# A change to a kernel

A Trainium2 kernel in raw Bass. Each change is traced through the code before it is run; then its result is given, and at the end why.

## The inputs

From the reference program:

~~~python
D_MODEL = 1024
BATCH = 1
SEQ = 1024
DEPTH = 1
DEC_BATCH = 8
DEC_SEQ = 8
PAST_LEN = 4096
PAGE_SIZE = 128
N_HEADS = 8
HEAD_DIM = 64
N_KV_HEADS = 2
GROUP = N_HEADS // N_KV_HEADS
ATTN_DIM = N_HEADS * HEAD_DIM
KV_DIM = N_KV_HEADS * HEAD_DIM
N_IDX_HEADS = 4
IDX_DIM = 64
TOPK_MAX = 256
CONV_DIM = D_MODEL - ATTN_DIM
CONV_WIDTH = 3
MIX_DIM = ATTN_DIM + CONV_DIM
D_FF = 2816
PLE_DIM = 256
ROPE_THETA = 10000.0
RMS_EPS = 1e-6
Q_BLOCK = 128
_SPLITS = (ATTN_DIM, KV_DIM, KV_DIM, N_IDX_HEADS * IDX_DIM, IDX_DIM, N_IDX_HEADS, CONV_DIM, CONV_DIM, CONV_DIM)
PROJ_DIM = ATTN_DIM + 2 * KV_DIM + N_IDX_HEADS * IDX_DIM + IDX_DIM + N_IDX_HEADS + 3 * CONV_DIM
kernel_name = 'hybrid_dsa_shortconv_macaron_step'
_drawn_inputs = setup_inputs
def setup_inputs(seed: int = 0) -> dict:
    key = jax.random.key(seed)
    ks = jax.random.split(key, 32)
    f32 = jnp.float32
    n_pages = PAST_LEN // PAGE_SIZE
    n_pool = (DEC_BATCH * n_pages * 5) // 4
    def nrm(k, shape, scale):
        return jax.random.normal(k, shape, f32) * scale
    def gain(k, shape):
        return 1.0 + 0.05 * jax.random.normal(k, shape, f32)
    page_table = jax.random.permutation(ks[0], n_pool)[:DEC_BATCH * n_pages].reshape(DEC_BATCH, n_pages).astype(jnp.int32)
    return {
        'x_prompt': nrm(ks[1], (BATCH, SEQ, D_MODEL), 1.0),
        'x_sample': nrm(ks[2], (DEC_BATCH, DEC_SEQ, D_MODEL), 1.0),
        'cache_k': nrm(ks[3], (DEPTH, n_pool, PAGE_SIZE, N_KV_HEADS, HEAD_DIM), 1.0),
        'cache_v': nrm(ks[4], (DEPTH, n_pool, PAGE_SIZE, N_KV_HEADS, HEAD_DIM), 1.0),
        'cache_idx_k': nrm(ks[5], (DEPTH, n_pool, PAGE_SIZE, IDX_DIM), 1.0),
        'state_conv': nrm(ks[6], (DEPTH, DEC_BATCH, CONV_WIDTH - 1, CONV_DIM), 1.0),
        'page_table': page_table,
        'p_prompt': nrm(ks[7], (DEPTH, BATCH, SEQ, PLE_DIM), 1.0),
        'p_sample': nrm(ks[8], (DEPTH, DEC_BATCH, DEC_SEQ, PLE_DIM), 1.0),
        'g_ffn1': gain(ks[9], (DEPTH, D_MODEL)),
        'w1_gate': nrm(ks[10], (DEPTH, D_MODEL, D_FF), D_MODEL ** -0.5),
        'w1_up': nrm(ks[11], (DEPTH, D_MODEL, D_FF), D_MODEL ** -0.5),
        'w1_down': nrm(ks[12], (DEPTH, D_FF, D_MODEL), D_FF ** -0.5),
        'g_mix': gain(ks[13], (DEPTH, D_MODEL)),
        'w_in': nrm(ks[14], (DEPTH, D_MODEL, PROJ_DIM), D_MODEL ** -0.5),
        'conv_w': nrm(ks[15], (DEPTH, CONV_WIDTH, CONV_DIM), CONV_WIDTH ** -0.5),
        'w_out': nrm(ks[16], (DEPTH, MIX_DIM, D_MODEL), MIX_DIM ** -0.5),
        'g_ffn2': gain(ks[17], (DEPTH, D_MODEL)),
        'w2_gate': nrm(ks[18], (DEPTH, D_MODEL, D_FF), D_MODEL ** -0.5),
        'w2_up': nrm(ks[19], (DEPTH, D_MODEL, D_FF), D_MODEL ** -0.5),
        'w2_down': nrm(ks[20], (DEPTH, D_FF, D_MODEL), D_FF ** -0.5),
        'g_ple': gain(ks[21], (DEPTH, D_MODEL)),
        'w_ple_gate': nrm(ks[22], (DEPTH, D_MODEL, D_MODEL), D_MODEL ** -0.5),
        'w_ple_proj': nrm(ks[23], (DEPTH, PLE_DIM, D_MODEL), PLE_DIM ** -0.5),
        'g_final': gain(ks[24], (D_MODEL,)),
    }
def setup_inputs(seed=0):
    import zlib
    import numpy as np
    out = dict(_drawn_inputs(seed))
    spreads = {}
    factors = {'g_ffn2': 3.735, 'g_ple': 7.362}
    for name, (base, spread) in spreads.items():
        noise = np.random.default_rng([zlib.crc32(name.encode()), seed]).standard_normal(out[name].shape)
        drawn = base * np.exp(spread * noise) if base else spread * noise
        out[name] = __import__('jax').numpy.asarray(drawn.astype(out[name].dtype))
    for name, factor in factors.items():
        out[name] = (out[name] * factor).astype(out[name].dtype)
    return out
~~~

## The kernel

This version passes the check below. Parts that the changes do not touch are left out, as marked.

~~~python
import numpy as np
import concourse.bass as bass
from concourse import mybir
from contextlib import ExitStack
f32, f32r, bf16, i32 = mybir.dt.float32, mybir.dt.float32r, mybir.dt.bfloat16, mybir.dt.int32
ALU, ACT, AX = mybir.AluOpType, mybir.ActivationFunctionType, mybir.AxisListType
D, FF = 1024, 2816
SEQ, NB, DT = 1024, 8, 8
T = SEQ + NB * DT
KT, FT = D // 128, FF // 128
PAIRS = FT // 2
PAST, PAGE = 4096, 128
PAGES = PAST // PAGE
NPOOL = NB * PAGES * 5 // 4
TOPK = 256
HALF = PAST // 2
HW = HALF + DT
NS = PAST + DT
CH = [(0, 364), (364, 362), (726, 362)]
N_IN, N_OUT, N_PLE = 21, 8, 8
T_K, T_Q, T_V, T_CONV = 3, 4, 8, 9
NEG = -3.0e38
STRUCK = -3.3e38
# ... lines 24 to 64 left out
def program(nc, x_in, consts_in, ident_in, sel_in, wg_in, ptab_in, rope_in, w_gu, w_d, w_ring, w_pp,
            idx_pages, kv_pages, p_in, y_out, k_out, v_out, ik_out, conv_out, x_spill, idx_flat):
    ctx = ExitStack()
    with ctx:
        def at(name, shape, dt, offset):
            return nc.alloc_sbuf_tensor_at(name, shape, dt, offset=16512 + offset)
        def sem(name):
            return ctx.enter_context(nc.semaphore(name))
# ... lines 73 to 76 left out
        ident = at("ident", [128, 2, 128], f32, 832)
        tri = ident[:, 1, :]
        sel = at("sel", [128, NB, 64], bf16, 1856)
        conv_st = at("conv_st", [128, 4, NB, 2], f32, 2880)
        iw = at("iw", [128, 9, 4], f32, 3136)
        conv_new = at("conv_new", [128, 4, 18], f32, 3296)
        ptab = at("ptab", [1, NB * PAGES], i32, 3584)
        mx = at("mx", [128, 2], f32, 4640)
        nb = at("nb", [128, 2], f32, 4672)
# ... lines 86 to 92 stand in the diff
        x = at("x", [128, KT, T], f32, 6144)
        convf = at("convf", [128, 4, T], f32, 6144)
        tb = [at(f"tb{i}", [128, T], f32, 23552 + 4352 * i) for i in range(4)]
        attn = at("attn", [128, 4, T], f32, 23552)
        xn_hi = at("xn_hi", [128, KT, T], f32r, 40960)
# ... lines 98 to 134 left out
        keep = at("keep", [128, 6], i32, 4704)
        thr = at("thr", [128, 6], i32, 4736)
        cand = at("cand", [128, 6], i32, 4768)
        bit_i = at("bit_i", [128, 6], i32, 4896)
        ties = at("ties", [128, 1024], mybir.dt.float16, 207616)
        iqbd = at("iqbd", [128, 4, 64], f32, 209664)
        ikn = at("ikn", [128, 4, DT], f32, 210688)
        Wm = at("Wm", [128, 2, 64], f32, 210816)
        WT = at("WT", [128, 2, 128], f32, 211328)
        kn = at("kn", [128, NB * DT], f32, 212352)
        idxp = [at(f"idxp{s}", [128, 4, 512], f32, 40960 + 8192 * s) for s in range(2)]
        R = [at(f"R{s}", [128, 2, 512], f32, 57344 + 4096 * s) for s in range(2)]
        S0 = at("S0", [128, HW], f32, 65536)
# ... lines 148 to 158 stand in the diff
        PTa = [at(f"PTa{s}", [128, PAGES + 1, 64], f32, 73792 + 8448 * s) for s in range(2)]
        kv = [at(f"kv{s}", [128, PAGES, 256], f32, 110592 + 32768 * s) for s in range(3)]
        pe_raw = at("pe_raw", [128, 2, T], f32, 152576)
        pe_hi = at("pe_hi", [128, 2, T], f32r, 135168)
        pe_lo = at("pe_lo", [128, 2, T], f32r, 143872)
# ... lines 164 to 167 left out
        ps = ctx.enter_context(nc.psum_tensor("ps", [128, 8, 512], f32))
# ... lines 169 to 174 left out
        x_loaded = [sem(f"x_loaded{c}") for c in range(3)]
        consts_loaded, sel_loaded, sel_ready, memset_done = sem("consts_loaded"), sem("sel_loaded"), sem("sel_ready"), sem("memset_done")
        sq_done, ssq_done, sums_done, rms_done, recip_done = sem("sq_done"), sem("ssq_done"), sem("sums_done"), sem("rms_done"), sem("recip_done")
        diag_done, spread_done, xnf_done, xn_hi_done = sem("diag_done"), sem("spread_done"), sem("xnf_done"), sem("xn_hi_done")
        xn_pool, xn_dve = sem("xn_pool"), sem("xn_dve")
        F = []
        for f in range(2):
            F.append({n: sem(f"ffn{f}_{n}") for n in (
                "gu_loaded", "d_loaded", "gu_hi_done", "gu_ready", "d_hi_done", "d_ready", "gate_done", "up_done",
                "silu_done", "hmul_done", "h_hi_done", "h_ready", "down_done", "acc_done")})
        idx_gathered, x_spilled, rope_loaded = sem("idx_gathered"), sem("x_spilled"), sem("rope_loaded")
        wi_loaded = [sem(f"wi_loaded{s}") for s in range(2)]
# ... lines 187 to 193 stand in the diff
        v_t, v_copied = sem("v_t"), sem("v_copied")
# ... lines 195 to 201 stand in the diff
        s_mm, s_evac, s_mx, s_nb, s_exp, s_ri, s_norm = sem("s_mm"), sem("s_evac"), sem("s_mx"), sem("s_nb"), sem("s_exp"), sem("s_ri"), sem("s_norm")
        s_tr, s_pt, s_pv, s_o = sem("s_tr"), sem("s_pt"), sem("s_pv"), sem("s_o")
        x_back, mix_hi, mixa_ready, mixc_ready, wo_added = [sem(f"x_back{j}") for j in range(4)], sem("mix_hi"), sem("mixa_ready"), sem("mixc_ready"), sem("wo_added")
        pe_loaded, pe_hi_done, pe_ready = sem("pe_loaded"), sem("pe_hi_done"), sem("pe_ready")
        pp_loaded = [sem(f"pp_loaded{s}") for s in range(2)]
        pp_hi_done, pp_ready = sem("pp_hi_done"), sem("pp_ready")
        pg_done, pj_done, sig_done, pmul_done, ple_done = sem("pg_done"), sem("pj_done"), sem("sig_done"), sem("pmul_done"), sem("ple_done")
        stored = sem("stored")
        y_stored = sem("y_stored")
        def wait(eng, s, v):
            if v > 0:
                eng.wait_ge(s, v)
# ... lines 214 to 224 left out
        def add_square(eng, k, c, m):
# ... lines 226 to 230 left out
            wait(eng, ssq_done, done - 1)
            eng.tensor_tensor(ssq[:, o:o + n], (sq[k][0] if m == 1 else ssq)[:, o:o + n], sq[k][m][:, o:o + n], ALU.add).then_inc(ssq_done, 1)
# ... lines 233 to 237 left out
        def _(sp):
            sp.dma_start(x[:, :, 0:CH[0][1]], x_in[:, :, 0:CH[0][1]]).then_inc(x_loaded[0], 16)
            for dst, src in ((consts[:, :], consts_in), (ident[:, :, :], ident_in), (ptab[:, :], ptab_in),
# ... lines 241 to 246 left out
            def gather(i, j):
                for r, page in enumerate(page_numbers(i * PAGES + j)):
# ... lines 249 to 266 left out
            def ring_load(w):
                wait(sp, wi_ready, w - 1)
# ... lines 269 to 277 left out
            for w in range(2, N_IN):
                ring_load(w)
            sp.wait_ge(rope_pool, 1)
# ... lines 281 to 283 left out
            sp.wait_ge(z_free, 3 * T_V + 3)
            sp.dma_start(v_out, vT[:, :]).then_inc(stored, 16)
            sp.wait_ge(z_done, 3 * N_IN)
            sp.wait_ge(idx_gathered, 16 * NB * PAGES)
            def idx_load(kc):
                wait(sp, si_mm, 2 * (kc - 1))
# ... lines 290 to 293 left out
            def kv_load(b):
                with sp.Fori(0, PAGES // 8) as j:
                    for r, page in enumerate(page_numbers(j * 8 + b * PAGES)):
                        sp.dma_start(kv[b % 3][:, bass.ds(j * 8 + r, 1), :], kv_pages[bass.ds(page, 1)].rearrange("o p n -> p o n")).then_inc(kv_loaded[b % 3], 16)
            sp.wait_ge(rope_pool, 5)
            kv_load(0)
            sp.wait_ge(conv_done, 4)
# ... lines 301 to 306 stand in the diff
                kv_load(b)
            sp.wait_ge(s_pv, NB - 1)
            ring_load(N_IN)
            ring_load(N_IN + 1)
            sp.wait_ge(x_spilled, 48)
# ... lines 312 to 315 left out
            for w in range(N_IN + 2, N_IN + N_OUT):
                ring_load(w)
            sp.wait_ge(wi_ready, N_IN + N_OUT)
# ... lines 319 to 321 left out
            ring_load(N_IN + N_OUT)
            ring_load(N_IN + N_OUT + 1)
# ... lines 324 to 326 left out
            for m in range(N_PLE):
                wait(sp, pp_ready, m - 1)
                sp.dma_start(pp_raw[m % 2][:, :, :], w_pp[m]).then_inc(pp_loaded[m % 2], 16)
                if m + 2 < N_PLE:
                    ring_load(N_IN + N_OUT + m + 2)
# ... lines 332 to 337 left out
        def _(pool):
# ... lines 339 to 349 left out
            def ffn(f):
                s_ = F[f]
                pool.drain().then_inc(s_["gu_ready"], 1)
                pool.drain().then_inc(s_["d_ready"], 1)
                def split_gu(i, s):
                    pool.wait_ge(s_["gu_loaded"], i * 32 + 16 * (s + 1))
                    pool.wait_ge(s_["up_done"], i * 6 + (3 * s + 1))
                    nc.gpsimd.tensor_tensor(gu_hi[s][:, :, :, :], raw_gu[:, :, :, :], zero[:, :].unsqueeze(2).unsqueeze(3).to_broadcast([128, 2, KT, 128]), ALU.add).then_inc(s_["gu_hi_done"], 1)
                    pool.wait_ge(s_["gu_hi_done"], i * 2 + (s + 1))
                    nc.gpsimd.tensor_tensor(gu_lo[s][:, :, :, :], raw_gu[:, :, :, :], gu_hi[s][:, :, :, :].bitcast(f32), ALU.subtract).then_inc(s_["gu_ready"], 1)
                def split_d(i):
                    pool.wait_ge(s_["down_done"], i * 24 + W_READY)
                    for s in range(2):
                        pool.wait_ge(s_["d_loaded"], i * 32 + 16 * (s + 1))
                        nc.gpsimd.tensor_tensor(d_hi[:, s, :], raw_d[:, :], zero[:, :].to_broadcast([128, D]), ALU.add).then_inc(s_["d_hi_done"], 1)
# ... lines 365 to 368 left out
                if f == 1:
                    pool.wait_ge(z_done, 3 * (N_IN + N_OUT))
# ... lines 371 to 377 left out
            def ring_lo(w):
                pool.wait_ge(wi_hi_done, w + 1)
                nc.gpsimd.tensor_tensor(wi_lo[w % 2][:, :, :], wraw[w % 2][:, :, :], wi_hi[w % 2][:, :, :].bitcast(f32), ALU.subtract).then_inc(wi_ready, 1)
            ffn(0)
            ring_lo(0)
            norm(1, ffn_tail())
            nc.gpsimd.memset(iqbd[:, :, :], 0.0).then_inc(prep_zero, 1)
            for w in range(1, 5):
                ring_lo(w)
            def step(ins, s, count):
                count[0] += 1
                ins.then_inc(s, 1)
                pool.wait_ge(s, count[0])
# ... lines 391 to 396 stand in the diff
                    pool.wait_ge(z_free, 3 * t + 3)
                    if t == T_K:
                        pool.wait_ge(rope_loaded, 16)
                    g.tensor_tensor(z[:, :], z[:, :], rope[:, 0, :], ALU.mult)
                    step(g.tensor_tensor(zs[:, :], zs[:, :], rope[:, 1, :], ALU.mult), rope_pstep, rsteps)
                    g.tensor_tensor(dst, z[:, :], zs[:, :], ALU.add).then_inc(rope_pool, 1)
# ... lines 403 to 409 stand in the diff
                    st = lambda ins: step(ins, conv_step, csteps)
                    pool.wait_ge(z_free, 3 * t + 3)
                    st(g.tensor_tensor(u[:, :], u[:, :], a[:, :], ALU.mult))
                    g.tensor_copy(conv_new[:, j, 0:2], u[:, SEQ - 2:SEQ])
                    g.tensor_copy(conv_new[:, j, 2:18].rearrange("p (b t) -> p b t", t=2), us(u)[:, :, DT - 2:DT])
                    for lag in (1, 2):
                        g.tensor_scalar(cstmp[:, lag - 1, :, :], conv_st[:, j, :, :], tap(j, 2 - lag), None, ALU.mult)
                    g.tensor_scalar(yb[:, :], u[:, :], tap(j, 2), None, ALU.mult)
                    for lag in (1, 2):
                        st(g.tensor_scalar(a[:, :], u[:, :], tap(j, 2 - lag), None, ALU.mult))
# ... lines 420 to 428 stand in the diff
            pool.wait_ge(qbd_zero, 1)
            pool.wait_ge(rope_pool, 5)
            for gg in range(4):
                for n in range(2):
                    last = g.tensor_copy(qbd[64 * n:64 * n + 64, :, 32 * n + 8 * gg:32 * n + 8 * gg + 8],
# ... lines 434 to 443 stand in the diff
                g.tensor_tensor(xn_lo[:, 4:8, o:o + n], convf[:, :, o:o + n], xn_hi[:, 4:8, o:o + n].bitcast(f32), ALU.subtract).then_inc(mixc_ready, 1)
            ring_lo(N_IN + 1)
            for w in range(N_IN + 2, N_IN + N_OUT):
                ring_lo(w)
            ffn(1)
            ring_lo(N_IN + N_OUT)
# ... lines 450 to 452 left out
            for m in range(N_PLE):
                if m:
                    ring_lo(N_IN + N_OUT + m)
# ... lines 456 to 458 left out
        def _(act):
# ... lines 460 to 491 left out
            def ring_hi(w):
                act.wait_ge(wi_loaded[w % 2], 16 * (w // 2 + 1))
                if w in (0, N_IN + N_OUT):
                    act.wait_ge(F[w // N_IN]["up_done"], 4 + 6 * PAIRS)
                elif w < N_IN + N_OUT:
                    wait(act, z_done, 3 * (w - 1))
                else:
                    wait(act, pg_done, 3 * (w - 1 - N_IN - N_OUT))
                A(wi_hi[w % 2][:, :, :], wraw[w % 2][:, :, :], ACT.Copy).then_inc(wi_hi_done, 1)
            def evac(t):
                for c, (o, n) in enumerate(CH):
                    act.wait_ge(z_done, 3 * t + c + 1)
                    z = ps[:, (3 * t + c) % 6, 0:n]
                    if t < T_V:
                        dst, swp = (tb[0], tb[1]) if t % 2 == 0 else (tb[2], tb[3])
                        if c == 0:
# ... lines 508 to 510 left out
                            elif t <= 4:
                                wait(act, rope_dve, t - 1)
                            else:
                                act.wait_ge(rope_pool, t - 4)
# ... lines 515 to 521 left out
                            src = (32 * (q ^ 1)) % (64 if t == 2 else 128)
                            last = A(swp[32 * q:32 * q + 32, o:o + n], z[src:src + 32], ACT.Copy)
                        last.then_inc(z_free, 1)
                    elif t == T_V:
                        A(vT[:, o:o + n], z, ACT.Copy).then_inc(z_free, 1)
                    else:
# ... lines 528 to 534 stand in the diff
                o, n = CH[c]
                act.dma_start(x[:, :, o:o + n], x_in[:, :, o:o + n]).then_inc(x_loaded[c], 16)
            norm(0, first_norm(), "down")
            ffn(0)
            ring_hi(0)
            norm(1, ffn_tail(), "down")
# ... lines 541 to 548 left out
            for b in range(2, 8):
                for h in range(4):
                    for o in range(0, 128 * (b + 1), 512):
                        n = min(512, 128 * (b + 1) - o)
                        act.wait_ge(idx_mm, q + 1)
                        wait(act, idx_acc, q - 1)
                        A(rl[:, q % 2, 0:n], ps[:, 6 + q % 2, 0:n], ACT.Relu).then_inc(idx_relu, 1)
                        q += 1
            for t in range(3, N_IN):
                evac(t)
                if t + 2 < N_IN:
# ... lines 560 to 564 left out
            for i in range(2):
                act.wait_ge(v_t, 3 + i)
                A(vn[:, 4 * i:4 * i + 4, :].rearrange("p a b -> p (a b)"), ps[0:DT, 6 + i, :], ACT.Copy).then_inc(v_copied, 1)
            for kc in range(9):
                n = 512 if kc < 8 else DT
                for gr in range(2):
                    act.wait_ge(si_mm, 2 * kc + gr + 1)
                    if gr == 0:
                        wait(act, si_w, kc - 1)
                    A(R[kc % 2][:, gr, 0:n], ps[:, 2 * (kc % 2) + gr, 0:n], ACT.Relu).then_inc(si_relu, 1)
                act.wait_ge(si_w, kc + 1)
                half, o = (kc // 4, (kc % 4) * 512) if kc < 8 else (1, HALF)
                A(S0[64 * half:64 * half + 64, o:o + n], ps[64 * half:64 * half + 64, 4 + kc % 2, 0:n], ACT.Copy).then_inc(si_evac, 1)
            G = 0
            def pt_evac(u, G):
                nblk = u // 8 + 1
                for o in range(0, nblk, 4):
                    k = min(4, nblk - o)
                    act.wait_ge(tr_done, G + 1)
                    if o == 0:
                        wait(act, pv_done, u - 1)
                    A(PT[u % 2][:, o:o + k, :].rearrange("p a b -> p (a b)"), ps[:, 4 + G % 2, 0:128 * k], ACT.Copy).then_inc(pt_done, 1)
                    G += 1
                return G
            for u in range(65):
                if u < 64:
                    n = 128 * (u // 8 + 1)
                    act.wait_ge(nb_done, u + 1)
                    A(Sx[u % 2][:, 0:n], Sx[u % 2][:, 0:n], ACT.Exp, bias=nb[:, u % 2:u % 2 + 1], scale=0.125,
                      accum_out=rs[:, u % 2:u % 2 + 1]).then_inc(exp_done, 1)
                if u >= 1:
                    G = pt_evac(u - 1, G)
            for b in range(NB + 1):
                if b < NB:
                    act.wait_ge(s_nb, b + 1)
                    A(Sa[b % 2][:, :], Sa[b % 2][:, :], ACT.Exp, bias=nb[0:64, b % 2:b % 2 + 1], scale=0.125,
                      accum_out=rs[0:64, b % 2:b % 2 + 1]).then_inc(s_exp, 1)
                if b >= 1:
                    a = b - 1
                    for gr in range(5):
                        act.wait_ge(s_tr, 5 * a + gr + 1)
                        if gr == 0:
                            wait(act, s_pv, a - 1)
                        if gr < 4:
                            A(PTa[a % 2][:, 8 * gr:8 * gr + 8, :].rearrange("p a b -> p (a b)"), ps[:, 4 + (5 * a + gr) % 2, 0:512], ACT.Copy).then_inc(s_pt, 1)
                        else:
                            A(PTa[a % 2][0:DT, PAGES, :], ps[0:DT, 4 + (5 * a + gr) % 2, 0:64], ACT.Copy).then_inc(s_pt, 1)
# ... lines 612 to 614 left out
            act.wait_ge(conv_done, 4)
# ... lines 616 to 635 left out
            def ple_hi(m):
# ... lines 637 to 639 left out
                wait(act, pj_done, 3 * (m - 1))
# ... lines 641 to 644 left out
            def sigmoid(m, c):
                o, n = CH[c]
                act.wait_ge(pg_done, 3 * m + c + 1)
                wait(act, pmul_done, 3 * (m - 1) + c + 1)
# ... lines 649 to 661 left out
        def _(dve):
            v = nc.vector
            dve.wait_ge(consts_loaded, 16 * 5)
            def norm(k, order, add):
                for what, c, m in order:
# ... lines 667 to 685 left out
                    elif what == "scale":
                        dve.wait_ge(spread_done, 3 * k + c + 1)
                        out = sq[k][m][:, o:o + n] if k < 4 else y[:, m, o:o + n]
                        v.scalar_tensor_tensor(out=out, in0=x[:, m, o:o + n], scalar=gain(k, m),
                                               in1=ps[:, 3 + c, 0:n], op0=ALU.mult, op1=ALU.mult).then_inc(xnf_done, 1)
# ... lines 691 to 694 left out
            def ffn(f):
                s_ = F[f]
                dve.drain().then_inc(s_["hmul_done"], 3)
                dve.drain().then_inc(s_["acc_done"], 2)
                def h_parts(i):
                    for s in range(2):
                        for c, (o, n) in enumerate(CH):
# ... lines 702 to 704 left out
                            v.tensor_tensor(hf[:, c, 0:n], silu[:, c, 0:n], ps[:, 3 + c, 0:n], ALU.mult).then_inc(s_["hmul_done"], 1)
                            dve.wait_ge(s_["h_hi_done"], u + 1)
                            v.tensor_tensor(h_lo[:, s, o:o + n], hf[:, c, 0:n], h_hi[:, s, o:o + n].bitcast(f32), ALU.subtract).then_inc(s_["h_ready"], 1)
                def add(i, c, m):
                    o, n = CH[c]
                    dve.wait_ge(s_["down_done"], i * 24 + (W_READY + 8 * c + m + 1))
                    v.scalar_tensor_tensor(out=x[:, m, o:o + n], in0=ps[:, 6 + m % 2, 0:n], scalar=0.5,
                                           in1=x[:, m, o:o + n], op0=ALU.mult, op1=ALU.add).then_inc(s_["acc_done"], 1)
# ... lines 713 to 720 left out
            def step(ins, s):
                count[id(s)] = count.get(id(s), 0) + 1
                ins.then_inc(s, 1)
                dve.wait_ge(s, count[id(s)])
# ... lines 725 to 729 left out
            for t in range(3):
                z, zs = (tb[0], tb[1]) if t % 2 == 0 else (tb[2], tb[3])
                dst = iqT[:, t, :] if t < 2 else ikT[:, :]
                dve.wait_ge(z_free, 3 * t + 3)
                v.tensor_tensor(z[:, :], z[:, :], rope[:, 0, :], ALU.mult)
                step(v.tensor_tensor(zs[:, :], zs[:, :], rope[:, 1, :], ALU.mult), rope_step)
                v.tensor_tensor(dst, z[:, :], zs[:, :], ALU.add).then_inc(rope_dve, 1)
# ... lines 737 to 755 left out
            for b in range(2, 8):
                sc = block_cols(b)
                for h in range(4):
                    for o in range(0, 128 * (b + 1), 512):
                        n = min(512, 128 * (b + 1) - o)
                        dve.wait_ge(idx_relu, q + 1)
                        wait(dve, idx_acc, q)
                        if h == 0:
                            v.tensor_scalar(sc[:, o:o + n], rl[:, q % 2, 0:n], iw[:, b, 0:1], None, ALU.mult).then_inc(idx_acc, 1)
                        else:
                            v.scalar_tensor_tensor(out=sc[:, o:o + n], in0=rl[:, q % 2, 0:n], scalar=iw[:, b, h:h + 1],
                                                   in1=sc[:, o:o + n], op0=ALU.mult, op1=ALU.add).then_inc(idx_acc, 1)
# ... lines 768 to 781 left out
            def reach(cand_f, op, out):
                for b in range(2, 8):
                    last = v.tensor_scalar(hit[b - 2][:, :], block_cols(b), cand_f[:, b - 2:b - 1], None, op, ALU.add,
                                           accum_out=out[:, b - 2:b - 1])
                return last
            v.memset(bit_f[:, :], float(2 ** 31))
            v.memset(cand[:, :].bitcast(f32), 0.0)
            dve.drain()
            reach(cand[:, :].bitcast(f32), ALU.is_ge, reached)
            dve.drain()
            v.tensor_scalar(thr[:, :], reached[:, :], TOPK - 0.5, -1.0, ALU.is_lt, ALU.mult)
            v.tensor_scalar(bit_f[:, :], bit_f[:, :], 0.5, None, ALU.mult)
            dve.drain()
            v.tensor_copy(bit_i[:, :], bit_f[:, :])
            dve.drain()
            v.tensor_tensor(cand[:, :], thr[:, :], bit_i[:, :], ALU.bitwise_xor)
            dve.drain()
            with dve.Fori(0, 31) as i:
                reach(cand[:, :].bitcast(f32), ALU.is_ge, reached)
                dve.drain()
                v.scalar_tensor_tensor(out=keep[:, :], in0=reached[:, :], scalar=TOPK - 0.5, in1=bit_f[:, :], op0=ALU.is_ge, op1=ALU.mult)
                dve.drain()
                v.tensor_scalar(bit_f[:, :], bit_f[:, :], 0.5, None, ALU.mult)
                v.tensor_tensor(thr[:, :], thr[:, :], keep[:, :], ALU.bitwise_xor)
                dve.drain()
                v.tensor_copy(bit_i[:, :], bit_f[:, :])
                dve.drain()
                v.tensor_tensor(cand[:, :], thr[:, :], bit_i[:, :], ALU.bitwise_xor)
                dve.drain()
            t_f = thr[:, :].bitcast(f32)
            last = reach(t_f, ALU.is_gt, reached)
            last.then_inc(hits_done, 1)
            dve.drain()
            v.tensor_scalar(room[:, :], reached[:, :], -1.0, float(TOPK), ALU.mult, ALU.add)
            dve.drain()
            for b in range(2, 8):
                sc, n, t = block_cols(b), 128 * (b + 1), t_f[:, b - 2:b - 1]
                v.tensor_scalar(equal[:, 0:n], sc, t, None, ALU.is_equal)
                dve.drain()
                v.tensor_tensor_scan(ties[:, 0:n], equal[:, 0:n], equal[:, 0:n], 0.0, ALU.add, ALU.max)
                dve.drain()
                v.scalar_tensor_tensor(out=ties[:, 0:n], in0=ties[:, 0:n], scalar=room[:, b - 2:b - 1], in1=equal[:, 0:n], op0=ALU.is_gt, op1=ALU.mult)
                dve.drain()
                v.scalar_tensor_tensor(out=sc, in0=sc, scalar=t, in1=ties[:, 0:n], op0=ALU.is_lt, op1=ALU.add)
                dve.drain()
                v.tensor_scalar(sc, sc, OFF, None, ALU.mult)
            dve.drain()
            dve.wait_ge(si_evac, 9)
            dve.wait_ge(s0_pad, 1)
            step(v.tensor_tensor(S0[64:128, HALF:HW], S0[64:128, HALF:HW], causal8, ALU.add), stop_step)
            def o_evac(k):
                dve.wait_ge(pv_done, 2 * k + 2)
                b, g_ = divmod(k, 4)
                v.tensor_copy(attn[:, g_, 128 * b:128 * b + 128], ps[:, 6 + k % 2, 0:128]).then_inc(o_done, 1)
            groups = [0]
# ... lines 837 to 842 stand in the diff
                dve.wait_ge(qk_done, u + 1)
                if u >= 2:
                    dve.wait_ge(tr_done, groups[u - 1])
                v.tensor_tensor_reduce(out=Sx[s][:, 0:n], in0=ps[:, 2 * s:2 * s + 2, :].rearrange("p a b -> p (a b)")[:, 0:n],
                                       in1=block_cols(u // 8), scale=1.0, scalar=NEG, op0=ALU.add, op1=ALU.max,
# ... lines 848 to 870 stand in the diff
            st(v.tensor_copy(cnt[64:128, 3:4], cnt[0:64, 1:2]))
            st(v.tensor_tensor(cnt[:, 4:5], cnt[:, 0:1], cnt[:, 2:3], ALU.add))
            st(v.tensor_tensor(cnt[:, 4:5], cnt[:, 4:5], cnt[:, 3:4], ALU.add))
            st(v.tensor_scalar(cnt[:, 5:6], cnt[:, 4:5], -1.0, float(TOPK), ALU.mult, ALU.add))
            st(v.tensor_tensor_scan(cum[:, :], eqb[:, :], eqb[:, :], 0.0, ALU.add, ALU.max))
            st(v.scalar_tensor_tensor(out=cum[:, :], in0=cum[:, :], scalar=cnt[:, 5:6], in1=eqb[:, :], op0=ALU.is_le, op1=ALU.mult))
            st(v.tensor_tensor(Wk[:, :], Wk[:, :], cum[:, :], ALU.add))
            v.tensor_scalar(smask[:, :], Wk[:, :], -1.0, -OFF, ALU.add, ALU.mult).then_inc(smask_ready, 1)
            o_evac(31)
            def s_out(b):
                dve.wait_ge(s_pv, b + 1)
                for n in range(2):
                    last = v.tensor_copy(attn[64 * n:64 * n + 64, :, SEQ + 8 * b:SEQ + 8 * b + 8],
                                         ps[64 * n:64 * n + 64, 6 + b % 2, 32 * n:32 * n + 32].rearrange("p (g t) -> p g t", t=DT))
                last.then_inc(s_o, 1)
            dve.wait_ge(smask_ready, 1)
            for b in range(NB):
                s = b % 2
                for kc in range(9):
                    q = 9 * b + kc
                    n = 512 if kc < 8 else DT
# ... lines 892 to 894 left out
                    v.tensor_scalar(Sa[s][:, 512 * kc:512 * kc + n], ps[0:64, q % 4, 0:n], 1.0, None, ALU.mult, ALU.max,
                                    accum_out=mx9[:, s, kc:kc + 1]).then_inc(s_evac, 1)
                dve.wait_ge(s_evac, 9 * (b + 1))
                v.tensor_reduce(mx[0:64, s:s + 1], mx9[:, s, :], axis=AX.X, op=ALU.max).then_inc(s_mx, 1)
                dve.wait_ge(s_mx, b + 1)
                v.tensor_scalar(nb[0:64, s:s + 1], mx[0:64, s:s + 1], -0.125, None, ALU.mult).then_inc(s_nb, 1)
# ... lines 901 to 907 stand in the diff
            for c, (o, n) in enumerate(CH):
                dve.wait_ge(mix_hi, 2 * c + 2)
                v.tensor_tensor(xn_lo[:, 0:4, o:o + n], attn[:, :, o:o + n], xn_hi[:, 0:4, o:o + n].bitcast(f32), ALU.subtract).then_inc(mixa_ready, 1)
            def residual(m, c):
                o, n = CH[c]
                w = N_IN + m
                dve.wait_ge(x_back[m // 2], 16)
                dve.wait_ge(z_done, 3 * w + c + 1)
                v.tensor_tensor(x[:, m, o:o + n], ps[:, (3 * w + c) % 6, 0:n], x[:, m, o:o + n], ALU.add).then_inc(wo_added, 1)
# ... lines 917 to 925 left out
            def embed(m, c):
# ... lines 927 to 930 left out
                v.tensor_tensor(hf[:, c, 0:n], silu[:, c, 0:n], ps[:, 3 + c, 0:n], ALU.mult).then_inc(pmul_done, 1)
                dve.wait_ge(pmul_done, q + 1)
                v.tensor_tensor(x[:, m, o:o + n], x[:, m, o:o + n], hf[:, c, 0:n], ALU.add).then_inc(ple_done, 1)
# ... lines 934 to 942 left out
        def _(pe):
            mm = nc.tensor.matmul
            def split_mm(out, hi, lo, mhi, mlo, first, last):
                mm(out, hi, mhi, start=first, stop=False)
                mm(out, hi, mlo, start=False, stop=False)
                return mm(out, lo, mhi, start=False, stop=last)
            def norm(k, order, part):
                for what, c, m in order:
                    n = CH[c][1]
                    starts = (0, 128, n - 128)
                    if what == "sums":
                        pe.wait_ge(ssq_done, steps_to(k, c, KT - 2, KT - 1))
                        for j, o in enumerate(starts):
                            o_ = CH[c][0] + o
                            last = mm(ps[:, c, j:j + 1], ssq[:, o_:o_ + 128], ones[:, 0:1], start=True, stop=True)
# ... lines 958 to 1005 left out
            def ffn_free(f):
                pe.drain().then_inc(F[f]["down_done"], W_READY)
                pe.drain().then_inc(F[f]["up_done"], 4)
# ... lines 1009 to 1011 left out
            for t in range(3):
                def free(c, t=t):
                    if t == 0:
                        normed(pe, 1, c)
                    wait(pe, z_free, 3 * t + c - 5)
# ... lines 1017 to 1025 left out
            for b in range(2, 8):
                for h in range(4):
                    for o in range(0, 128 * (b + 1), 512):
                        n = min(512, 128 * (b + 1) - o)
                        p0 = 64 * (h % 2)
                        wait(pe, idx_relu, q - 1)
# ... lines 1032 to 1037 left out
            for gr in range(2):
                last = nc.tensor.transpose(ps[:, 6, 128 * gr:128 * gr + 128], WT[:, gr, :], ident[:, 0, :])
            last.then_inc(wm_t, 1)
            with pe.Fori(0, (N_IN - 3) // 2) as i:
                for e in range(2):
                    t0 = 3 + e
                    ring_tile(t0 % 2, 3 * t0, lambda: pe.wait_ge(wi_ready, i * 2 + (t0 + 1)),
                              lambda c: pe.wait_ge(z_free, i * 6 + (3 * t0 + c - 5)))
            pe.wait_ge(z_free, 3 * T_V + 3)
            pe.wait_ge(wm_ready, 1)
            for i in range(2):
                for j in range(4):
                    last = nc.tensor.transpose(ps[:, 6 + i, 128 * j:128 * j + 128], vT[:, 128 * (4 * i + j):128 * (4 * i + j) + 128], ident[:, 0, :])
                last.then_inc(v_t, 1)
            for i in range(2):
                pe.wait_ge(v_copied, i + 1)
                for j in range(4):
                    o = SEQ + DT * (4 * i + j)
                    last = nc.tensor.transpose(ps[0:DT, 6 + i, 128 * j:128 * j + 128], vT[:, o:o + DT], ident[:, 0, :])
                last.then_inc(v_t, 1)
            pe.wait_ge(z_free, 3 * N_IN)
            pe.wait_ge(prep_dve, 1)
            pe.wait_ge(wm_ready, 1)
            def si_logits(kc):
                n = 512 if kc < 8 else DT
                if kc < 8:
                    pe.wait_ge(idx_loaded[kc % 2], 16 * (kc // 2 + 1))
                for gr in range(2):
                    wait(pe, si_relu, 2 * (kc - 2) + gr + 1)
                    for pr in range(2):
                        rhs = idxp[kc % 2][:, 2 * gr + pr, :] if kc < 8 else ikn[:, 2 * gr + pr, :]
                        last = mm(ps[64 * pr:64 * pr + 64, 2 * (kc % 2) + gr, 0:n], iqbd[:, 2 * gr + pr, :], rhs, start=True, stop=True)
                    last.then_inc(si_mm, 1)
            si_logits(0)
            for kc in range(9):
                if kc < 8:
                    si_logits(kc + 1)
                n = 512 if kc < 8 else DT
                half = kc // 4 if kc < 8 else 1
                pe.wait_ge(si_relu, 2 * kc + 2)
                wait(pe, si_evac, kc - 1)
                for gr in range(2):
                    last = mm(ps[64 * half:64 * half + 64, 4 + kc % 2, 0:n], Wm[:, gr, :], R[kc % 2][:, gr, 0:n], start=gr == 0, stop=gr == 1)
                last.then_inc(si_w, 1)
            pe.wait_ge(rope_pool, 5)
            pe.wait_ge(v_copied, 4)
            pe.wait_ge(si_evac, 9)
            def qk(u):
                b, r = divmod(u, 8)
                g_, n_ = divmod(r, 2)
                wait(pe, smax_done, u - 1)
                for a, o in enumerate(range(0, 128 * (b + 1), 512)):
                    n = min(512, 128 * (b + 1) - o)
                    last = mm(ps[:, 2 * (u % 2) + a, 0:n], qT[64 * n_:64 * n_ + 64, g_, 128 * b:128 * b + 128],
                              kT[64 * n_:64 * n_ + 64, o:o + n], start=True, stop=True)
# ... lines 1093 to 1116 stand in the diff
            pe.wait_ge(smask_ready, 1)
            def s_qk(b):
                pe.wait_ge(kv_loaded[b % 3], 16 * PAGES * (b // 3 + 1))
                for kc in range(9):
                    q = 9 * b + kc
                    n = 512 if kc < 8 else DT
                    half, o = (kc // 4, (kc % 4) * 512) if kc < 8 else (1, HALF)
                    wait(pe, s_evac, q - 3)
                    out = ps[0:64, q % 4, 0:n]
                    rhs = kv[b % 3][:, 4 * kc:4 * kc + 4, 0:128] if kc < 8 else kn[:, DT * b:DT * b + DT]
                    mm(out, qbd[:, b, :], rhs, start=True, stop=False)
                    mm(out, sel[64 * half:64 * half + 64, b, :], smask[64 * half:64 * half + 64, o:o + n], start=False, stop=True).then_inc(s_mm, 1)
            s_qk(0)
            for b in range(NB):
# ... lines 1131 to 1151 stand in the diff
            def free(c, m):
                if m == 0:
                    pe.wait_ge(mixa_ready, c + 1)
                    pe.wait_ge(mixc_ready, c + 1)
                wait(pe, wo_added, 3 * m + c - 5)
            for m in range(N_OUT - 1):
                w = N_IN + m
# ... lines 1159 to 1165 left out
            w_last = N_IN + N_OUT - 1
# ... lines 1167 to 1181 left out
            def gate(m, what, c):
                w = N_IN + N_OUT + m
                if what == "head":
                    if m == 0:
                        normed(pe, 3, c)
                    wait(pe, pmul_done, 3 * (m - 1) + c + 1)
# ... lines 1188 to 1190 left out
            for m in range(N_PLE - 1):
                pe.wait_ge(wi_ready, N_IN + N_OUT + m + 1)
# ... lines 1193 to 1199 left out
            pe.wait_ge(wi_ready, N_IN + N_OUT + N_PLE)
# ... lines 1201 to 1206 left out
def kernel(**inputs):
# ... lines 1208 to 1234 left out
    ident = np.stack([np.eye(128), np.where(p[None, :] > p[:, None], NEG, 0)], 1).astype(np.float32)
# ... lines 1236 to 1278 left out
~~~

## The check

Each version is built for the chip and then run in the instruction-level simulator with its race detector on. The run must end, and the outputs must be finite and agree with the reference within bounds. A version can fail by a data race, a semaphore race, a deadlock, NaN or inf, wrong values, a read of memory that it has not written, or a refusal by the build. The simulator fills memory that was never written with NaN and refuses most reads of bytes that still belong to an earlier tile. The race detector takes semaphore waits and drains, with what follows from them, as order. Queue order serves between TensorE's matmuls and transposes, except in the row-tile case below; on another engine it does not order a compute instruction's write after an earlier compute instruction's read, whatever the distance. It also counts as data races, when nothing orders them, two engines on one PSUM bank and 32-partition quadrant, reads included; two matmuls from different row tiles of one tiling mode into one bank and quadrant; and two Pool instructions in which different Q7 cores both read or both write the same 16 partitions, the cores being counted from each operand's start partition. A wait on an engine's compute instruction covers its earlier compute instructions. Most reads of SBUF or PSUM bytes last written under another tensor's name are refused, padding included.

## Change 1, to the kernel above

~~~diff
--- before.py
+++ after.py
@@ -86,7 +86,6 @@
         rs = at("rs", [128, 2], f32, 4704)
         ri = at("ri", [128, 2], f32, 4736)
         mx9 = at("mx9", [64, 2, 9], f32, 4768)
-        tau = at("tau", [128, 1], f32, 4864)
         cnt = at("cnt", [128, 8], f32, 4896)
         cstmp = at("cstmp", [128, 2, NB, 2], f32, 4928)
         wgt = at("wgt", [128, 2, 128], f32, 5056)
@@ -148,11 +147,12 @@
         Wk = at("Wk", [128, HW], f32, 73760)
         eqb = at("eqb", [128, HW], bf16, 81984)
         cum = at("cum", [128, HW], f32, 86112)
-        vals = at("vals", [128, TOPK], f32, 94336)
-        valsB = at("valsB", [64, TOPK], f32, 95360)
+        small = [at(f"small{j}", [128, 1], f32 if j < 3 else i32, 94336 + 32 * j) for j in range(7)]
+        s_reached, s_other, s_bit_f, s_keep, s_thr, s_cand, s_bit_i = small
         smask = at("smask", [128, HW], bf16, 96384)
         qbd = at("qbd", [128, NB, 64], f32, 100512)
         vn = at("vn", [DT, NB, 128], f32, 102560)
+        dg = at("dg", [128, 2, 128], f32, 5056)
         Sx = [at("Sx0", [128, 1024], f32, 205568), at("Sx1", [128, 1024], f32, 40960)]
         PT = [at("PT0", [128, 8, 128], f32, 45056), at("PT1", [128, 8, 128], f32, 49152)]
         Sa = [at(f"Sa{s}", [64, NS], f32, 40960 + 16416 * s) for s in range(2)]
@@ -187,7 +187,7 @@
         wi_hi_done, wi_ready, z_done, z_free = sem("wi_hi_done"), sem("wi_ready"), sem("z_done"), sem("z_free")
         iw_out, iw_done, iw_copied = sem("iw_out"), sem("iw_done"), sem("iw_copied")
         rope_step, rope_dve = sem("rope_step"), sem("rope_dve")
-        rope_pstep, rope_pool, conv_step, conv_done = sem("rope_pstep"), sem("rope_pool"), sem("conv_step"), sem("conv_done")
+        rope_pstep, rope_pool, conv_step, conv_summed, conv_done = sem("rope_pstep"), sem("rope_pool"), sem("conv_step"), sem("conv_summed"), sem("conv_done")
         idx_mm, idx_relu, idx_acc = sem("idx_mm"), sem("idx_relu"), sem("idx_acc")
         prep_zero, prep_dve, wt_done, wm_t, wm_ready = sem("prep_zero"), sem("prep_dve"), sem("wt_done"), sem("wm_t"), sem("wm_ready")
         kn_ready, qbd_zero, qbd_ready, s0_pad = sem("kn_ready"), sem("qbd_zero"), sem("qbd_ready"), sem("s0_pad")
@@ -195,7 +195,7 @@
         idx_loaded = [sem(f"idx_loaded{s}") for s in range(2)]
         si_mm, si_relu, si_w, si_evac = sem("si_mm"), sem("si_relu"), sem("si_w"), sem("si_evac")
         top_step, hits_done = sem("top_step"), sem("hits_done")
-        qk_done, smax_done, nb_done, exp_done, ri_done, norm_done = sem("qk_done"), sem("smax_done"), sem("nb_done"), sem("exp_done"), sem("ri_done"), sem("norm_done")
+        qk_done, smax_done, nb_done, exp_done, ri_done, dg_done = sem("qk_done"), sem("smax_done"), sem("nb_done"), sem("exp_done"), sem("ri_done"), sem("dg_done")
         tr_done, pt_done, pv_done, o_done, mask_ready = sem("tr_done"), sem("pt_done"), sem("pv_done"), sem("o_done"), sem("mask_ready")
         stop_step, smask_ready = sem("stop_step"), sem("smask_ready")
         kv_loaded = [sem(f"kv_loaded{s}") for s in range(3)]
@@ -301,6 +301,7 @@
             sp.dma_start(conv_out, conv_new[:, :, :]).then_inc(stored, 16)
             sp.wait_ge(stored, 64)
             sp.wait_ge(o_done, 32)
+            sp.wait_ge(qbd_ready, 1)
             for b in range(1, NB):
                 if b >= 3:
                     sp.wait_ge(s_pv, b - 2)
@@ -391,6 +392,8 @@
             rsteps, csteps = [0], [0]
             g = nc.gpsimd
             for t in range(T_K, N_IN):
+                if t + 2 < N_IN:
+                    ring_lo(t + 2)
                 if t in range(T_K, T_V):
                     z, zs = (tb[0], tb[1]) if t % 2 == 0 else (tb[2], tb[3])
                     dst = kT[:, :] if t == T_K else qT[:, t - T_Q, :]
@@ -403,7 +406,7 @@
                     if t == T_K:
                         pool.wait_ge(rope_pool, 1)
                         g.tensor_copy(kn[:, :], kT[:, SEQ:T]).then_inc(kn_ready, 1)
-                if t >= T_CONV and (t - T_CONV) % 3 == 2:
+                if t >= T_CONV and (t - T_CONV) % 3 == 1:
                     j = (t - T_CONV) // 3
                     u, a, yb, cb = tb[0], tb[1], tb[3], tb[2]
                     us = lambda b_: b_[:, SEQ:T].rearrange("p (b t) -> p b t", t=DT)
@@ -420,9 +423,10 @@
                         g.tensor_tensor(yb[:, lag:SEQ], yb[:, lag:SEQ], a[:, 0:SEQ - lag], ALU.add)
                         g.tensor_tensor(us(yb)[:, :, lag:DT], us(yb)[:, :, lag:DT], us(a)[:, :, 0:DT - lag], ALU.add)
                         st(g.tensor_tensor(us(yb)[:, :, 0:lag], us(yb)[:, :, 0:lag], cstmp[:, lag - 1, :, 2 - lag:2], ALU.add))
+                    pool.drain().then_inc(conv_summed, 1)
+                if t >= T_CONV and (t - T_CONV) % 3 == 2:
+                    pool.wait_ge(z_free, 3 * t + 3)
                     g.tensor_tensor(convf[:, j, :], yb[:, :], cb[:, :], ALU.mult).then_inc(conv_done, 1)
-                if t + 2 < N_IN:
-                    ring_lo(t + 2)
             pool.wait_ge(z_done, 3 * N_IN)
             g.memset(S0[0:64, HALF:HW], NEG).then_inc(s0_pad, 1)
             g.memset(qbd[:, :, :], 0.0).then_inc(qbd_zero, 1)
@@ -434,10 +438,6 @@
                                          qT[64 * n:64 * n + 64, gg, SEQ:T].rearrange("p (b t) -> p b t", t=DT))
             last.then_inc(qbd_ready, 1)
             pool.wait_ge(qbd_ready, 1)
-            for u in range(64):
-                n = 128 * (u // 8 + 1)
-                pool.wait_ge(ri_done, u + 1)
-                g.tensor_scalar(Sx[u % 2][:, 0:n], Sx[u % 2][:, 0:n], ri[:, u % 2:u % 2 + 1], None, ALU.mult).then_inc(norm_done, 1)
             ring_lo(N_IN)
             for c, (o, n) in enumerate(CH):
                 pool.wait_ge(mix_hi, 2 * c + 1)
@@ -528,7 +528,8 @@
                         j, part = divmod(t - T_CONV, 3)
                         if c == 0 and part == 0:
                             act.wait_ge(rope_pool, 5)
-                            wait(act, conv_done, j)
+                        if c == 0:
+                            wait(act, conv_done if part == 2 else conv_summed, j)
                         A(tb[part][:, o:o + n], z, ACT.Copy).then_inc(z_free, 1)
             act.wait_ge(x_loaded[0], 16)
             for c in (1, 2):
@@ -837,6 +838,23 @@
             for u in range(64):
                 groups.append(groups[-1] + (u // 8 + 1 + 3) // 4)
             dve.wait_ge(conv_done, 4)
+            st = lambda ins: step(ins, stop_step)
+            def sample_bit(j):
+                if j == 0:
+                    v.memset(s_bit_f[:, :], float(2 ** 31))
+                    st(v.memset(s_cand[:, :].bitcast(f32), 0.0))
+                st(v.tensor_scalar(eqb[:, :], S0[:, :], s_cand[:, :].bitcast(f32), None, ALU.is_ge, ALU.add, accum_out=s_reached[:, :]))
+                v.tensor_copy(s_other[0:64, :], s_reached[64:128, :])
+                st(v.tensor_copy(s_other[64:128, :], s_reached[0:64, :]))
+                st(v.tensor_tensor(s_reached[:, :], s_reached[:, :], s_other[:, :], ALU.add))
+                if j == 0:
+                    st(v.tensor_scalar(s_thr[:, :], s_reached[:, :], TOPK - 0.5, -1.0, ALU.is_lt, ALU.mult))
+                else:
+                    st(v.scalar_tensor_tensor(out=s_keep[:, :], in0=s_reached[:, :], scalar=TOPK - 0.5, in1=s_bit_f[:, :], op0=ALU.is_ge, op1=ALU.mult))
+                    v.tensor_tensor(s_thr[:, :], s_thr[:, :], s_keep[:, :], ALU.bitwise_xor)
+                st(v.tensor_scalar(s_bit_f[:, :], s_bit_f[:, :], 0.5, None, ALU.mult))
+                st(v.tensor_copy(s_bit_i[:, :], s_bit_f[:, :]))
+                st(v.tensor_tensor(s_cand[:, :], s_thr[:, :], s_bit_i[:, :], ALU.bitwise_xor))
             for u in range(64):
                 n = 128 * (u // 8 + 1)
                 s = u % 2
@@ -848,23 +866,17 @@
                                        accum_out=mx[:, s:s + 1]).then_inc(smax_done, 1)
                 dve.wait_ge(smax_done, u + 1)
                 v.tensor_scalar(nb[:, s:s + 1], mx[:, s:s + 1], -0.125, None, ALU.mult).then_inc(nb_done, 1)
-                cur = S0 if u < 2 else Wk
-                r = u // 2
-                if u % 2 == 0:
-                    step(v.max(vals[:, 8 * r:8 * r + 8], cur[:, :]), stop_step)
-                else:
-                    step(v.match_replace(Wk[:, :], vals[:, 8 * r:8 * r + 8], cur[:, :], STRUCK), stop_step)
                 dve.wait_ge(exp_done, u + 1)
                 v.reciprocal(ri[:, s:s + 1], rs[:, s:s + 1]).then_inc(ri_done, 1)
+                dve.wait_ge(ri_done, u + 1)
+                v.tensor_scalar(dg[:, s, :], ident[:, 0, :], ri[:, s:s + 1], None, ALU.mult).then_inc(dg_done, 1)
+                if u % 2 == 1:
+                    sample_bit(u // 2)
                 if u >= 3 and u % 2 == 1:
                     o_evac((u - 3) // 2)
-            st = lambda ins: step(ins, stop_step)
-            st(v.tensor_copy(valsB[:, :], vals[64:128, ::-1]))
-            st(v.tensor_tensor(valsB[:, :], valsB[:, :], vals[0:64, :], ALU.max))
-            st(v.tensor_reduce(tau[0:64, :], valsB[:, :], axis=AX.X, op=ALU.min))
-            st(v.tensor_copy(tau[64:128, :], tau[0:64, :]))
-            st(v.tensor_scalar(Wk[:, :], S0[:, :], tau[:, :], None, ALU.is_gt, ALU.add, accum_out=cnt[:, 0:1]))
-            st(v.tensor_scalar(eqb[:, :], S0[:, :], tau[:, :], None, ALU.is_equal, ALU.add, accum_out=cnt[:, 1:2]))
+            tau = s_thr[:, :].bitcast(f32)
+            st(v.tensor_scalar(Wk[:, :], S0[:, :], tau, None, ALU.is_gt, ALU.add, accum_out=cnt[:, 0:1]))
+            st(v.tensor_scalar(eqb[:, :], S0[:, :], tau, None, ALU.is_equal, ALU.add, accum_out=cnt[:, 1:2]))
             v.tensor_copy(cnt[0:64, 2:3], cnt[64:128, 0:1])
             v.tensor_copy(cnt[64:128, 2:3], cnt[0:64, 0:1])
             v.memset(cnt[0:64, 3:4], 0.0)
@@ -901,7 +913,7 @@
                 dve.wait_ge(s_exp, b + 1)
                 v.reciprocal(ri[0:64, s:s + 1], rs[0:64, s:s + 1]).then_inc(s_ri, 1)
                 dve.wait_ge(s_ri, b + 1)
-                v.tensor_scalar(Sa[s][:, :], Sa[s][:, :], ri[0:64, s:s + 1], None, ALU.mult).then_inc(s_norm, 1)
+                v.tensor_scalar(dg[0:64, s, 0:64], ident[0:64, 0, 0:64], ri[0:64, s:s + 1], None, ALU.mult).then_inc(s_norm, 1)
                 if b >= 1:
                     s_out(b - 1)
             s_out(NB - 1)
@@ -1093,24 +1105,33 @@
                 last.then_inc(qk_done, 1)
             G = 0
             qk(0)
-            for u in range(64):
-                b, r = divmod(u, 8)
-                g_, n_ = divmod(r, 2)
-                if u < 63:
-                    qk(u + 1)
-                pe.wait_ge(norm_done, u + 1)
+            def transpose_probs(u, G):
+                b = u // 8
+                pe.wait_ge(dg_done, u + 1)
                 for o in range(0, b + 1, 4):
                     wait(pe, pt_done, G - 1)
                     for j in range(o, min(o + 4, b + 1)):
-                        last = nc.tensor.transpose(ps[:, 4 + G % 2, 128 * (j - o):128 * (j - o) + 128], Sx[u % 2][:, 128 * j:128 * j + 128], ident[:, 0, :])
+                        last = mm(ps[:, 4 + G % 2, 128 * (j - o):128 * (j - o) + 128], Sx[u % 2][:, 128 * j:128 * j + 128], dg[:, u % 2, :],
+                                  start=True, stop=True)
                     last.then_inc(tr_done, 1)
                     G += 1
+                return G
+            def pv(u, G):
+                b, r = divmod(u, 8)
+                g_, n_ = divmod(r, 2)
                 pe.wait_ge(pt_done, G)
                 wait(pe, o_done, u // 2 - 1)
                 for j in range(b + 1):
                     last = mm(ps[64 * n_:64 * n_ + 64, 6 + (u // 2) % 2, 0:128], V[:, j, 64 * n_:64 * n_ + 64], PT[u % 2][:, j, :],
                               start=j == 0, stop=j == b)
                 last.then_inc(pv_done, 1)
+            for u in range(65):
+                if u < 63:
+                    qk(u + 1)
+                if u >= 1:
+                    pv(u - 1, G)
+                if u < 64:
+                    G = transpose_probs(u, G)
             pe.wait_ge(qbd_ready, 1)
             pe.wait_ge(kn_ready, 1)
             pe.wait_ge(smax_done, 64)
@@ -1131,21 +1152,23 @@
                 if b + 1 < NB:
                     s_qk(b + 1)
                 pe.wait_ge(s_norm, b + 1)
-                for gr in range(5):
+                def transpose_group(gr):
                     k = 5 * b + gr
                     wait(pe, s_pt, k - 1)
-                    if gr < 4:
-                        for j in range(8):
-                            last = nc.tensor.transpose(ps[:, 4 + k % 2, 64 * j:64 * j + 64], Sa[b % 2][:, 128 * (8 * gr + j):128 * (8 * gr + j) + 128], ident[0:64, 0, 0:64])
-                    else:
-                        last = nc.tensor.transpose(ps[0:DT, 4 + k % 2, 0:64], Sa[b % 2][:, PAST:NS], ident[0:64, 0, 0:64])
+                    for j in range(8) if gr < 4 else (0,):
+                        o, n = 128 * (8 * gr + j), 128 if gr < 4 else DT
+                        last = mm(ps[0:n, 4 + k % 2, 64 * j:64 * j + 64], Sa[b % 2][:, o:o + n], dg[0:64, b % 2, 0:64], start=True, stop=True)
                     last.then_inc(s_tr, 1)
+                transpose_group(0)
                 wait(pe, s_o, b - 1)
                 if b == 0:
                     pe.wait_ge(o_done, 32)
+                for gr in range(4):
+                    transpose_group(gr + 1)
+                    pe.wait_ge(s_pt, 5 * b + gr + 1)
+                    for j in range(8 * gr, 8 * gr + 8):
+                        mm(ps[:, 6 + b % 2, 0:64], kv[b % 3][:, j, 128:256], PTa[b % 2][:, j, :], start=j == 0, stop=False)
                 pe.wait_ge(s_pt, 5 * (b + 1))
-                for j in range(PAGES):
-                    mm(ps[:, 6 + b % 2, 0:64], kv[b % 3][:, j, 128:256], PTa[b % 2][:, j, :], start=j == 0, stop=False)
                 mm(ps[:, 6 + b % 2, 0:64], vn[:, b, :], PTa[b % 2][0:DT, PAGES, :], start=False, stop=True).then_inc(s_pv, 1)
             pe.wait_ge(s_evac, 9 * NB)
             ffn_free(1)
~~~

### Trace

**1. Hunks, in diff order.**
- SBUF map: `tau`, `vals`, `valsB` go. Seven `small{j}` [128,1] tensors come at 94336+32j, and `dg` [128,2,128] f32 at 5056, the address of `wgt`.
- Semaphores: `conv_summed` added, `norm_done` becomes `dg_done`.
- SP: `sp.wait_ge(qbd_ready, 1)` before the `kv_load` loop.
- Pool: `ring_lo(t+2)` moves to the head of the iteration. The convolution sums move to part 1, and the product stays at part 2. The normalising loop goes.
- ACT: `evac` waits on `conv_summed` or `conv_done`.
- DVE: max/match_replace becomes a 32-step bit search, `sample_bit`. `dg` is ident times `ri`.
- PE prompt: matmul with `dg` instead of transpose, and `pv` runs one unit late.
- PE sample: the same matmul, with PV interleaved per group.

**2. Space.** HW = 2056. `cum` ends at 86112+8224 = 94336, exactly where `small0` starts. `small6` ends by 94532, below `smask` at 96384. `dg` spans 5056..6080, below `x` at 6144. All `small` bytes lie inside the old `vals`.

**3. `dg` over `wgt`.** Each half of `dg` is written in full by DVE before PE reads it: [:, s, :] in the prompt, [0:64, s, 0:64] in the sample phase. Could a reader of `wgt` still be pending? The users of `wgt` are left out. PE's earlier reads are covered, because DVE waits `qk_done` first. A later reuse of `wgt` cannot be judged from the printed lines.

**4. Pool convolution.** j=0 has t=9,10,11. At t=10 `pool.wait_ge(z_free, 33)` covers tb0 and tb1, all that the sums need (`u`, `a`, and tb3 as `yb`). At t=11 it waits for 36 and multiplies `yb` by `cb` = tb2. May ACT overwrite too early? For j=1, parts 0 and 1 wait `conv_summed` ≥ 1, which follows a drain after the last read of tb0 and tb1. Part 2 waits `conv_done` ≥ 1, after the read of tb2. For j=3 the values are 3 and 3. The next write of `yb` (t=13) follows the product's read (t=11) on the same engine, and queue order does not serve there. The `st(u*a)` in between waits `conv_step`, and that covers the product.

**5. `ring_lo` moved: a cycle?** In iteration t, `ring_lo(t+2)` waits `wi_hi_done` t+3. ACT issues `evac(t)` and then, by the printed `if t + 2 < N_IN`, works on t+2 (body left out). `evac(t)` needs Pool only through rope t−2 (`rope_pool` t−4 for t ≥ 5), or `conv_summed` j or `conv_done` j, which come from earlier iterations. For t=12: `conv_summed` 1 comes from t=10. For t=14: `conv_done` 1 from t=11. PE tile t needs `wi_ready` t+1, now met in iteration t−2. The last is t=18, w=20. No cycle.

**6. Removed Pool loop.** Its waits were `ri_done`, and its output was `norm_done`. The chain from `qbd` (which reads `qT`) to `o_done` went through it. SP's `kv_load(1)` could now overwrite `qT` bytes early, which `sp.wait_ge(qbd_ready, 1)` closes. PE still waits `qbd_ready` before `s_qk`.

**7. Prompt `dg`, `Sx`, `ri`.** PE waits `dg_done` u+1. DVE made that after `exp_done` u+1, so ACT's exponentials precede PE's read. Rewrite at u=2: DVE waits `tr_done` ≥ groups[1], unit 0's groups. At u=63 it waits groups[62], units 0..61, so slot 1's last reader, unit 61, is done. `ri` is read by the `dg` instruction and rewritten two units later, after later `smax_done` waits.

**8. Value of the product.** out[m,n] = Σk Sx[k,m]·dg[k,n] = Sx[n,m]·ri[n], the normalised transpose. `Sx` holds exponentials, so zeros of the diagonal meet only finite numbers. Both operands are f32 in SBUF, and the output is 128 columns of one bank: legal.

**9. Prompt order and deadlock.** PE: qk(0); qk(1), tr(0); qk(2), pv(0), tr(1); and so on, to pv(62), tr(63) and then pv(63).
- u=1: pv(0) needs pt_done 1. ACT does exp(1) first, which needs smax of unit 1. That needs only qk(1), already issued.
- u=40 (two groups): pv(39) needs all of unit 39's evacuations. ACT does them after exp(40), which needs qk(40) and `tr_done` through unit 38.
- DVE's `o_evac` at odd u waits `pv_done` u−1, that is pv(u−2), issued in iteration u−1. At u=63, pv(61) is in iteration 62.
- `pt_evac(u)` waits `pv_done` u−1, so PT[u%2] is free.
- Bank 4+G%2 is guarded by `pt_done` G−1. Banks 6 and 7 are guarded by `o_done` u//2−1.

This closes without a cycle.

**10. Bit search.** u odd gives j=0..31. At j=0 candidate 0.0 sets thr to −1 or 0, bit_f becomes 2^30, and cand = thr xor 2^30. j=1 tests 2^30 and j=31 tests 2^0: 1+31 trials, as in the prompt search with `Fori(0, 31)`. Partitions p and p+64 hold the two halves of one row. The exchange through `s_other` gives both the total, hence the same thr. Pad NEG lies far below real scores. At the end thr is the bit pattern of the 256th value, and the `tau` bitcast feeds the old greater/equal counts.

**11. Its hazards.** DVE program order does not make a read after write safe, as the Trainium skill's VectorE page says; the check asks for a wait or an explicit drain. Unstepped instructions are memset `s_bit_f`, the first copy to `s_other`, and the xor into `s_thr`. Each is followed by a stepped instruction before its result is read: memset `s_cand`, the second copy, the halving of `s_bit_f`. `s_keep` is stepped before `s_bit_f` is halved. Every two-tensor instruction starts both inputs at partition 0.

**12. `eqb` written earlier.** It spans 81984..86096 and is now written from u=1. Some tenants of that range are left out. Printed overlaps are `PTa` only, whose ACT writes follow `s_tr`, which PE reaches after `smask_ready`. PE's earlier readers are covered by DVE's `qk_done` wait.

**13. Sample phase.** The s=0 slice of `dg` is first rewritten at b=0, after `o_evac(31)` waited `pv_done` 64. At b=2 it follows `s_out(0)`, that is `s_pv` ≥ 1, so b=0's matmuls are over; at b=7, `s_out(5)`. PE's `s_norm` wait carries `s_exp`, so `Sa` is final. Group 4 gives n=8: ps[0:8, bank, 0:64], as ACT reads it.

**14. Interleaving.** b=0: group 0 in bank 4, group 1 in bank 5 (`s_pt` ≥ 0), wait s_pt 1, PV pages 0..7; group 2 in bank 4 needs s_pt 1, already met. Group 4 (bank 4) needs s_pt 3. At b=7, k=39 uses bank 5 with s_pt ≥ 38. Does a `start=True` disturb the open PV group? The Trainium skill's PSUM page says `first_mm` clears its own bank only. PV is in bank 6 or 7 and groups in 4 or 5, so the sum survives. `PTa` reuse is held by `s_pv` a−1. ACT's exp(b+1) needs s_qk(b+1), issued before PE waits: no cycle.

**15. Weighing.** No fault was found. The riskiest new access is PE's read of `dg` and `Sx` with DVE rewriting two units later. `dve.wait_ge(tr_done, groups[u - 1])` closes it, and `s_out` does so in the sample phase. What remains is unseen use of `wgt` and of the `eqb` bytes. The forecast is a pass.

Verdict before the run: it passes the check (chance of passing: 83 in 100).

### Result

The version passed the check.

## Why change 1 passed

A near version failed with a data race:

~~~text
RaceCondition: Single-core race (core 0)
WRITE(kv1_179) without proper synchronization with prior op READ(qT_122) which is Pool instruction #243, but this WRITE is only synchronized with Pool instructions through #241. The current op is SDMA packets on HWDGE queue of SP (qSPDynamicHW) engines 0,1,2,3,4,5,6,7,8,9,10,11,12,13,14,15 (#380 on engine 0).
Prior Instruction I-2699 :  PL TensorCopy wait:S[rope_pool]>=5 out=[dt.float32@qbd_167_set:[[512, 64], [64, 8], [1, 8]]] in=[dt.float32@qT_122_set+1024:[[4352, 64], [1, 64]]] 
[cut]
~~~

From that version to this one:

~~~diff
--- before.py
+++ after.py
@@ -302,4 +302,5 @@
             sp.wait_ge(stored, 64)
             sp.wait_ge(o_done, 32)
+            sp.wait_ge(qbd_ready, 1)
             for b in range(1, NB):
                 if b >= 3:
~~~

The easiest place to break was the removed Pool normalising loop. It stood after `pool.wait_ge(qbd_ready, 1)`, so its `norm_done` increments told PE that the `qbd` copies out of `qT` were finished. PE's `pv_done`, then DVE's `o_done`, passed that to SP, and `sp.wait_ge(o_done, 32)` sufficed before `kv_load(1)`. Now PE waits `dg_done` from DVE, and `o_done` no longer covers Pool's `qbd` copies (the message has the write synchronized with Pool only through #241, and the copy is #243); PE's own `qbd_ready` wait comes after the last `pv`. Batches 1 and 2 have no `s_pv` wait either.

`sp.wait_ge(qbd_ready, 1)` restores the order. The increment rides on the last of the eight copies, and by the check's rule a wait on an engine's compute instruction covers its earlier compute instructions. The near version differs by this line alone. Its message names WRITE(kv1_179) by an SP DMA against READ(qT_122) by a Pool TensorCopy into `qbd_167` that waits `rope_pool`>=5: offset 1024 on 64 partitions, the first copy (`gg` 0, `n` 0). The address of `qT` is not printed; the message shows the overlap.

The deciding rule, from the check's text, is that only waits, drains and what follows from them order the two accesses. The pass settles nothing about the chip.

The trace in hindsight. The forecast was right. Step 6 decided it: it saw that the chain from the `qbd` copies to `o_done` ran through the removed loop, and that `sp.wait_ge(qbd_ready, 1)` replaces it. Step 15 named the `dg` and `Sx` reuse as the riskiest new access; the near run instead shows the `kv_load(1)` write over `qT` as the one that breaks without its wait. Step 3, on other users of `wgt`, step 5, on ACT's left-out lines after `evac(t)`, and step 12, on unprinted tenants of the `eqb` range, rested on left-out lines. For the checker, the pass settles those doubts.

To carry over. When a change removes an engine's loop, list the earlier work on that engine which the loop's increments vouched for, and check that each DMA reusing those bytes still reaches a wait on that work.
